# A change to a kernel

A Trainium2 kernel in raw Bass. Each change is traced through the code before it is run; then its result is given, and at the end why.

## The inputs

From the reference program:

~~~python
D_MODEL = 1024
BATCH = 1
SEQ = 2048
DEPTH = 1
N_MIXERS = 2
N_SSM_LAYERS = (DEPTH + N_MIXERS - 1) // N_MIXERS
N_ATTN_LAYERS = DEPTH // N_MIXERS
SSM_EXPAND = 2
SSM_D_INNER = SSM_EXPAND * D_MODEL
SSM_HEAD_DIM = 64
SSM_HEADS = SSM_D_INNER // SSM_HEAD_DIM
SSM_STATE = 128
SSM_GROUPS = 8
SSM_HEADS_PER_GROUP = SSM_HEADS // SSM_GROUPS
SSM_CONV = 4
SSM_CHUNK = 256
SSM_CONV_DIM = SSM_D_INNER + 2 * SSM_GROUPS * SSM_STATE
SSM_IN_DIM = SSM_D_INNER + SSM_CONV_DIM + SSM_HEADS
ATTN_HEADS = 16
ATTN_HEAD_DIM = D_MODEL // ATTN_HEADS
MOBA_BLOCK = 256
MOBA_TOPK = 3
Q_BLOCK = 128
N_EXPERTS = 32
N_EXPERT_GROUPS = 4
EXPERTS_PER_GROUP = N_EXPERTS // N_EXPERT_GROUPS
TOP_K = 2
D_EXPERT = 512
DEEPNORM_ALPHA = (2.0 * DEPTH) ** 0.25
DEEPNORM_BETA = (8.0 * DEPTH) ** -0.25
LN_EPS = 1e-5
RMS_EPS = 1e-5
NEG_INF = -1e30
kernel_name = "hybrid_ssd_moba_grouped_moe_deepnorm"
~~~

The reference program's inputs, by name, type and shape:

~~~text
x: float32 [1, 2048, 1024]
c: float32 [1, 1024]
w_ada: float32 [1, 1024, 6144]
b_ada: float32 [1, 6144]
ln_g: float32 [1, 2, 1024]
ln_b: float32 [1, 2, 1024]
ssm_w_in: float32 [1, 1024, 6176]
ssm_conv_w: float32 [1, 4, 4096]
ssm_conv_b: float32 [1, 4096]
ssm_dt_bias: float32 [1, 32]
ssm_a_log: float32 [1, 32]
ssm_d: float32 [1, 32]
ssm_norm_w: float32 [1, 2048]
ssm_w_out: float32 [1, 2048, 1024]
attn_w_qkv: float32 [0, 1024, 3072]
attn_w_o: float32 [0, 1024, 1024]
w_router: float32 [1024, 32]
b_router: float32 [32]
moe_w_gate: float32 [1, 32, 1024, 512]
moe_w_up: float32 [1, 32, 1024, 512]
moe_w_down: float32 [1, 32, 512, 1024]
~~~

## The kernel

This version passes the check below. Parts that the changes do not touch are left out, as marked.

~~~python
from contextlib import ExitStack
from dataclasses import dataclass
import concourse.bass as bass
from concourse import mybir
F32 = mybir.dt.float32
F32R = mybir.dt.float32r
I32 = mybir.dt.int32
ALU = mybir.AluOpType
ACT = mybir.ActivationFunctionType
AX = mybir.AxisListType
P = 128
D = 1024
SEQ = 2048
KK = D // P
TT = SEQ // P
DI = 2048
GROUPS = 8
# ... lines 18 to 23 left out
SPANS = SEQ // SPAN
SUBS = SPAN // P
STEPS = GROUPS * SPANS
# ... lines 27 to 39 left out
MAXT = 64
NTAB = MAXT + 2
EARLY = 13
# ... lines 43 to 46 left out
def in_loop(i, low=0, high=1 << 30):
    return not isinstance(i, int) or low <= i < high
def constants(nc, k, ctx):
    block = ctx.enter_context(nc.Block())
# ... lines 51 to 73 left out
def clear_semaphores(nc, k):
    with nc.Block() as block:
        @block.gpsimd
        def _(pool):
            for s in k.used:
                pool.sem_clear(s)
def stage(nc, k, build, *args):
    with ExitStack() as semaphores:
        k.used, k.semaphores = [], semaphores
# ... lines 83 to 85 left out
class Tail:
# ... lines 87 to 89 left out
    gt: tuple
# ... lines 91 to 100 left out
def wait_low(eng, o, n):
    if n in BY_POOL:
        eng.wait_ge(o.wo_lo_pool, BY_POOL.index(n) + 1)
    else:
        eng.wait_ge(o.wo_lo, sum(q not in BY_POOL for q in range(n + 1)))
def projection_buffers(k, ctx, first):
    sb, ps, sem = k.makers(ctx)
# ... lines 108 to 113 left out
    o.m1, o.m2 = (sb(n, [P, EARLY * EGROUPS]) for n in "m1 m2".split())
    halves = [sb(n, [P, YTILES // 2, P], F32R) for n in ("yhi1b", "yhi1a", "ylo1b", "ylo1a")]
    o.r, o.h2t, o.h2, o.g1 = sb("r", [P, D]), sb("h2t", [P, KK, P]), sb("h2", [P, D]), sb("g1", [P, D])
# ... lines 117 to 135 left out
    o.a2, o.b2, o.a1, o.b1 = (wraw[q] for q in range(4))
# ... lines 137 to 139 left out
    o.op = [first, [ps(f"op1{n}", [P, 512]) for n in range(2)]]
# ... lines 141 to 143 left out
    (o.wo_scaled, o.wo_hi, o.wo_lo, o.wo_lo_pool, o.y_in, o.hi_done, o.lo_done, o.o_mm, o.adab_in, o.cols_ready,
     o.rows_tr, o.rows_set, o.rows_out) = (sem(n) for n in (
         "wo_scaled wo_hi_done wo_lo_done wo_lo_pool y_in yhi_done ylo_done o_mm adab_in cols_ready "
         "rows_tr rows_set rows_out").split())
    return o
def experts_buffers(k, ctx):
    sb, ps, sem = k.makers(ctx)
    x = Shared()
    x.FQ, x.GU, x.PIECES = FE // P, 4, 6
    E = EXPERTS
    x.nt_i, x.lp_i = sb("nt_i", [P, E], I32), sb("lp_i", [1, 1], I32)
    x.nt, x.end, x.base, x.cmp = (sb(n, [P, E]) for n in "nt end base cmp".split())
    x.slf, x.pf, x.tf = (sb(n, [P, 2 * TT]) for n in "slf pf tf".split())
    x.sl_i, x.p_i, x.t_i = (sb(n, [P, 2 * TT], I32) for n in "sl_i p_i t_i".split())
    x.tok1, x.before = sb("tok1", [P, TT]), sb("before", [P, 1])
# ... lines 159 to 167 left out
    def weights(*names):
        for n in names:
            homes[n] = sb("piece_" + n, [P, 4, 512], F32 if n.startswith("raw") else F32R)
# ... lines 171 to 180 left out
    x.raw, x.hi, x.lo = ([homes[f"{n}{q}"] for q in range(x.PIECES)] for n in ("raw", "hi", "lo"))
# ... lines 182 to 184 left out
    x.hi_done = [sem(f"w_hi_done{q}") for q in range(x.PIECES)]
    x.lo_done = [sem(f"w_lo_done{q}") for q in range(x.PIECES)]
    x.used = [sem(f"w_used{q}") for q in range(x.PIECES)]
    x.g2_in = sem("g2_in")
    return x
def output_buffers(k, ctx):
    sb, _, sem = k.makers(ctx)
# ... lines 192 to 202 left out
    sb("unused16", [P, D])
    w.ya = [sb(f"ya{n}", [P, D]) for n in range(OUT_RING)]
    w.xa = [sb("xa0", [P, D])] + xa
    sb("unused17", [P, D])
# ... lines 207 to 212 stand in the diff
        return k.d["w_gate" if q < 2 else "w_up"][0].rearrange("(kk p) f -> p kk f", p=P)[:, (q % 2) * 4:(q % 2) * 4 + 4, :]
    return k.d["w_down"][0].rearrange("(kk p) f -> p kk f", p=P)[:, :, (q - 4) * 512:(q - 3) * 512]
def mixer_steps(nc, k, first, out):
    with ExitStack() as ctx:
        own, later, own_sems = ExitStack(), ExitStack(), ExitStack()
        stay = k.semaphores
        sb, ps, sem = k.makers(own)
        k.tab = sb("tab", [P, 5, TT * HEADS])
        PIECES = CONV + 2
        RAW = 2
# ... lines 223 to 225 left out
        SLICES, XR, HR = 2 * KK, 4, 5
# ... lines 227 to 230 left out
        with ExitStack() as early:
            lent, _, _ = k.makers(early)
            nv, u, _, _ = (lent(n, [P, GROUPS, SUBS * RH]) for n in "nv u unused0 unused1".split())
# ... lines 234 to 263 left out
        raw = [sb(f"w_raw{r}", [P, KK, P]) for r in range(RAW)]
        wc = [[sb(f"w_{n}{m}", [P, KK, P], F32R) for n in ("hi", "lo")] for m in range(CONV)]
# ... lines 266 to 274 left out
        pj = first
# ... lines 276 to 278 left out
        o = projection_buffers(k, later, first)
        later.close()
        k.semaphores, kept = own_sems, len(k.used)
        k.g1, k.a1, k.b1, k.a2, k.b2 = o.g1, o.a1, o.b1, o.a2, o.b2
        sem = k.semaphore
# ... lines 284 to 287 left out
        small_in, bias_in, bias_one, slice_done, slice_added, wdt_hi_s, wdt_lo_s = (sem(n) for n in (
            "small_in bias_in bias_one slice_done slice_added wdt_hi_s wdt_lo_s").split())
        slice_in = [sem(f"slice_in{n}") for n in range(KK)]
        x_in = [sem(f"x_in{n}") for n in range(XR)]
        full, hm_hi, hm_lo, piece_dt, al_done, dts_done, dt_tr, par_done, v_done, chain, act_chain, ac_mm, end_mm = (
            sem(n) for n in ("full hm_hi hm_lo piece_dt al_done dts_done dt_tr par_done v_done chain act_chain ac_mm "
                             "end_mm").split())
# ... lines 295 to 304 left out
        def heads_of(row):
            return row[:].rearrange("p (g r) -> p g r", g=GROUPS).unsqueeze(2).to_broadcast([P, GROUPS, SUBS, RH])
# ... lines 307 to 309 left out
        c_in, c_th, csr_done, ada_in, ada_done = (sem(n) for n in "c_in c_th csr_done ada_in ada_done".split())
        (w_hi_s, w_lo_s, ac_in, zero_set, zero_out, proj, pj_read, halo, tap, th_done, silu, zmm, zth_done, zs_done,
         xs_tr, b_tr, g_mm, ymm, stmm, yn_tr, xs_out, bs_out, yt_out, diff, seg, ex, gm_done, wt, stm_done, st_done,
         t1_done, y_done, yn_done, sq_done, xdt_done, xend_done, xd_done, y3, gt, ms_done, rs_done) = (
             sem(n) for n in (
                 "w_hi_s w_lo_s ac_in zero_set zero_out proj pj_read halo tap th_done silu zmm zth_done zs_done "
                 "xs_tr b_tr g_mm ymm stmm yn_tr xs_out bs_out yt_out diff seg ex gm_done wt stm_done st_done "
                 "t1_done y_done yn_done sq_done xdt_done xend_done xd_done y3 gt ms_done rs_done").split())
        of_mixer = k.used[kept:]
# ... lines 319 to 328 stand in the diff
        SPG = SUBS * SPANS
        def updates(n):
            return n - n // SPG
        def cols(j, a=0, n=SUBS):
# ... lines 333 to 335 left out
        @block.sync
        def _(sp):
            def piece(n):
# ... lines 339 to 342 left out
                sp.dma_start(raw[n % RAW][:], w_cols[:, :, col:col + P]).then_inc(w_in[n % RAW], 16)
# ... lines 344 to 351 left out
            def rows(i):
# ... lines 353 to 358 left out
                sp.dma_start(dec[:].rearrange("p n t -> p (n t)"),
                             k.acd.rearrange("(i n) t -> i (n t)", i=STEPS)[(i % SPANS) * GROUPS + i // SPANS]
                             .partition_broadcast(P)).then_inc(ac_in, 16)
# ... lines 362 to 379 left out
            def x_piece(p):
# ... lines 381 to 383 left out
                sp.dma_start(xq[p % XR][:], k.d["x_t"][kk * P:(kk + 1) * P, b * SPAN:(b + 1) * SPAN]
                             ).then_inc(x_in[p % XR], 16)
# ... lines 386 to 390 left out
            def load_w(n):
# ... lines 392 to 395 left out
                if n == 6:
                    sp.wait_ge(gt, 2 * LAST)
# ... lines 398 to 400 left out
            def load_y(i, half):
                if 2 * i + half:
                    sp.wait_ge(o.lo_done, 2 * i + half)
                sp.dma_start(o.yraw[:], k.ytd[i][:, half * KK:(half + 1) * KK, :]).then_inc(o.y_in, 16)
            sp.dma_start(csr[:], k.d["c_row"][0].partition_broadcast(P)).then_inc(c_in, 16)
# ... lines 406 to 434 left out
            for i in range(STEPS + 1):
                g, q = i // SPANS, i % SPANS
                if 2 <= i + 1 < STEPS:
                    inputs(i + 1)
                if i == LAST:
# ... lines 440 to 442 left out
                    for h in range(2):
                        sp.wait_ge(y_stored[h], 32 * (STEPS - SPANS + 1))
                    load_y(0, 0)
                if i >= 2:
                    store(i - 2, 1)
                if i == LAST:
                    load_w(3)
                    load_y(0, 1)
                    load_w(4)
                if i < STEPS:
# ... lines 453 to 467 left out
                if i == STEPS:
                    for n in range(11, YTILES):
                        load_w(n)
                    load_y(1, 1)
                if i >= 1:
                    store(i - 1, 0)
                if 1 <= i < STEPS:
                    ada_load(i)
                if i == LAST:
                    load_w(5)
# ... lines 478 to 483 stand in the diff
                sp.wait_ge(y_stored[h], 32 * STEPS)
        @block.gpsimd
        def _(pool):
            def products(j, h):
# ... lines 488 to 505 left out
            def gate(j, h):
# ... lines 507 to 512 left out
                nc.gpsimd.tensor_tensor(x, x, zs[j % 2][:, 2 * h:2 * h + 2], ALU.mult).then_inc(gt, 1)
            def root(j, h):
                part = slice(2 * h, 2 * h + 2)
                pool.wait_ge(sq_done, 4 * j + 2 * h + 2)
                nc.gpsimd.tensor_tensor(ms[:, part], ss[:, part], k.eps[:], ALU.add).then_inc(ms_done, 1)
                pool.wait_ge(ms_done, 2 * j + h + 1)
                nc.gpsimd.tensor_tensor(rs[:, part], ms[:, part], k.negh[:], ALU.pow).then_inc(rs_done, 1)
            def low_w(n):
                pool.wait_ge(o.wo_hi, n + 1)
                nc.gpsimd.tensor_tensor(o.w_lo[n][:], o.wraw[SLOT[n]][:], o.w_hi[n][:].bitcast(F32), ALU.subtract
# ... lines 523 to 525 left out
            for j in range(STEPS):
# ... lines 527 to 537 left out
        @block.tensor
        def _(pe):
# ... lines 540 to 659 left out
            def tile0(n):
                if n == 0:
                    pe.wait_ge(pj_read, 2 * CONV * STEPS)
                pe.wait_ge(o.lo_done, 1 + n // KK)
# ... lines 664 to 670 left out
            def turn_rows():
                pe.wait_ge(o.cols_ready, 3)
                pe.wait_ge(zs_done, 2 * STEPS)
# ... lines 674 to 767 left out
        def _(act):
            def high(n):
# ... lines 770 to 777 left out
                nc.scalar.copy(w_hi[m], raw[n % RAW][:]).then_inc(w_hi_s, 1)
# ... lines 779 to 817 left out
            def squares(j, h):
                act.wait_ge(gt, 2 * j + h + 1)
                if j:
                    act.wait_ge(ms_done, 2 * j + h - 1)
                for a in range(2 * h, 2 * h + 2):
                    nc.scalar.activation(t1[h][:, a % 2], xw[:, a], ACT.Square, scale=0.5 * GW ** -0.5,
                                         accum_out=ss[:, a:a + 1]).then_inc(sq_done, 1)
            def gates(i, h):
                act.wait_ge(zmm, 2 * i + h + 1)
                if i >= 2:
                    act.wait_ge(gt, 2 * (i - 2) + h + 1)
                nc.scalar.activation(zs[i % 2][:, 2 * h:2 * h + 2].rearrange("p a n -> p (a n)"), pz[:], ACT.Tanh,
                                     scale=0.5).then_inc(zth_done, 1)
            def hm_high(b, first, last):
                for p in range(KK * b + first, KK * b + last):
                    kk = p % KK
                    if b != 1:
                        act.wait_ge(x_in[p % XR], 16 * (p // XR + 1))
# ... lines 836 to 862 left out
            def high_w(n):
# ... lines 864 to 868 left out
                elif n < 11:
                    act.wait_ge(zmm, 2 * STEPS)
                elif n == 11:
                    act.wait_ge(tap, 3 * CONV * STEPS)
                elif n == 12:
                    act.wait_ge(ada_done, STEPS)
                elif n == 13:
                    act.wait_ge(silu, CONV * STEPS)
                    act.wait_ge(xs_tr, 2 * STEPS)
                    act.wait_ge(g_mm, STEPS)
                else:
                    act.wait_ge(ymm, SUBS * STEPS)
# ... lines 881 to 887 left out
            def high_y(half, i=0):
                act.wait_ge(o.y_in, 16 * (2 * i + half + 1))
                if i:
                    act.wait_ge(ymm, SUBS * STEPS)
                    act.wait_ge(y_done, 2 * STEPS)
                    act.wait_ge(zero_out, 16 * GROUPS)
                nc.scalar.copy(o.yhi[i][half][:], o.yraw[:]).then_inc(o.hi_done, 1)
            def rows_of_ada():
# ... lines 896 to 898 left out
                act.dma_start(k.adad.rearrange("r (q t) -> (r q) t", t=P), o.turned[0:4 * KK, 0:P]).then_inc(o.rows_out, 16)
# ... lines 900 to 904 left out
            act.dma_start(dtb[:], k.d["dt_bias"].partition_broadcast(P)).then_inc(small_in, 16)
            act.dma_start(al[:], k.d["a_log"].partition_broadcast(P)).then_inc(small_in, 16)
            act.dma_start(k.drow[:], k.d["d_skip"].partition_broadcast(P)).then_inc(small_in, 16)
# ... lines 908 to 1024 left out
        def _(dve):
            def low(n):
                dve.wait_ge(w_hi_s, n + 1)
                nc.vector.tensor_tensor(w_lo[n % PIECES], raw[n % RAW][:], w_hi[n % PIECES].bitcast(F32), ALU.subtract
                                        ).then_inc(w_lo_s, 1)
# ... lines 1030 to 1060 left out
            def segments(i):
                dve.wait_ge(ac_in, 16 * (i + 1))
                nc.vector.tensor_tensor(dec[:], dec[:], k.tab[:, 1, cols(i)].unsqueeze(2)
                                        .to_broadcast([P, SUBS * RH, P]), ALU.subtract).then_inc(diff, 1)
# ... lines 1065 to 1093 left out
            def combine(j, h):
# ... lines 1095 to 1097 left out
                if j:
                    dve.wait_ge(sq_done, 4 * j + 2 * h - 2)
# ... lines 1100 to 1119 left out
            def low_y(half, i=0):
                dve.wait_ge(o.hi_done, 2 * i + half + 1)
                if i and half:
                    dve.wait_ge(sq_done, SUBS * STEPS)
                nc.vector.tensor_tensor(o.ylo[i][half][:], o.yraw[:], o.yhi[i][half][:].bitcast(F32), ALU.subtract
                                        ).then_inc(o.lo_done, 1)
            def ada_columns():
                dve.wait_ge(o.adab_in, 16)
                dve.wait_ge(ada_done, STEPS)
# ... lines 1129 to 1143 left out
            def hm_full(p):
                kk = p % KK
                dve.wait_ge(x_in[p % XR], 16 * (p // XR + 1))
# ... lines 1147 to 1226 left out
            nc.vector.tensor_tensor(wdt_hl[:, :, HEADS:], wdt[:], wdt_hl[:, :, 0:HEADS].bitcast(F32), ALU.subtract
# ... lines 1228 to 1234 left out
            low(2)
            low(3)
            hm_parts(1, 0, KK)
            conv(0, 0)
            low(4)
            gate_by_sigmoid(0, 0)
            low(5)
# ... lines 1242 to 1260 left out
            for i in range(1, STEPS):
                j, here = i - 1, i < STEPS
# ... lines 1263 to 1366 left out
            normed(LAST, 1)
            low_w(15)
            low_y(1, 1)
        out_projection(nc, k, o, x, out_sems, of_mixer, block, first, Tail(
# ... lines 1371 to 1377 stand in the diff
        "row_in mix rb_in p_ready exp_q eq_ready pos_mm chain_q").split())
    (e.wr_in, e.t_done, e.r_done, e.bn_done, e.mv_done, e.ve_done, e.rstd_done, e.nmr_done, e.xn_done, e.xa_out,
     e.ha_done, e.h2_done, e.h2_out, e.tr_done, e.ht_done, e.lg_mm, e.xm_done, e.xa_done, e.x_in) = (sem(n) for n in (
         "wr_in t_done r_done bn_done mv_done ve_done rstd_done nmr_done xn_done xa_out "
         "ha_done h2_done h2_out trh_done ht_done lg_mm xm_done xa_done xo_in").split())
    return e
def out_projection(nc, k, o, x, e, of_mixer, block, first, tail):
# ... lines 1385 to 1390 left out
    position, total = first
    flat = yraw[:].rearrange("p m t -> p (m t)")
    mixed = h2t[:].rearrange("p q t -> p (q t)")
    y_in, hi_done, lo_done, o_mm = o.y_in, o.hi_done, o.lo_done, o.o_mm
    eq = flat[:, 0:NE]
    gs, gh, i1 = (flat[:, (2 * E + n * EGROUPS) * EARLY:(2 * E + (n + 1) * EGROUPS) * EARLY] for n in range(3))
    row_in, mix, rb_in, p_ready, exp_done, eq_ready, pos_mm, chain = (
        e.row_in, e.mix, e.rb_in, e.p_ready, e.exp_done, e.eq_ready, e.pos_mm, e.chain)
    wr_in, t_done, r_done, bn_done, mv_done, ve_done, rstd_done, nmr_done = (
        e.wr_in, e.t_done, e.r_done, e.bn_done, e.mv_done, e.ve_done, e.rstd_done, e.nmr_done)
    xn_done, xa_out, ha_done, h2_done, h2_out, tr_done, ht_done, lg_mm, xm_done, xa_done, x_in = (
        e.xn_done, e.xa_out, e.ha_done, e.h2_done, e.h2_out, e.tr_done, e.ht_done, e.lg_mm, e.xm_done, e.xa_done, e.x_in)
# ... lines 1403 to 1410 left out
    def probs(n):
        return flat[:, 0:n * E] if n == EARLY else flat[:, NE:NE + n * E]
    def others(n):
        return flat[:, n * E:2 * n * E] if n == EARLY else flat[:, NE + n * E:NE + 2 * n * E]
    @block.sync
    def _(sp):
        def load_y(i, half):
            sp.wait_ge(lo_done, 2 * i + half)
            sp.dma_start(yraw[:], k.ytd[bass.ds(i, 1)].rearrange("a p m t -> (a p) m t")
                         [:, half * HALF:(half + 1) * HALF, :]).then_inc(y_in, 16)
# ... lines 1421 to 1426 stand in the diff
            if in_loop(i, 1):
# ... lines 1428 to 1442 stand in the diff
        loop(sp, step)
        sp.wait_ge(o_mm, 2 * TT)
        for q in range(x.PIECES):
            sp.dma_start(x.raw[q][:], first_weights(k, q)).then_inc(x.loaded[q], 16)
        sp.wait_ge(xm_done, TT)
        sp.dma_start(x.g2[:], k.adad[3].partition_broadcast(P)).then_inc(x.g2_in, 16)
    @block.gpsimd
    def _(pool):
        def step(i, b):
            pool.wait_ge(ve_done, i + 1)
            nc.gpsimd.tensor_tensor(rstd[:], ve[:], k.negh[:, 0:1], ALU.pow).then_inc(rstd_done, 1)
            pool.wait_ge(xn_done, i + 1)
            pool.wait_ge(ha_done, i + 1)
            nc.gpsimd.tensor_tensor(r[:], r[:], k.a1[:], ALU.mult).then_inc(xm_done, 1)
            pool.wait_ge(xm_done, i + 1)
            nc.gpsimd.tensor_tensor(r[:], r[:], k.b1[:], ALU.add).then_inc(xa_done, 1)
            if not in_loop(i, 2) and in_loop(i, 1):
# ... lines 1460 to 1469 stand in the diff
            q = 0
            for yp, wp in ((yhi, w_hi), (yhi, w_lo), (ylo, w_hi)):
                for m in range(YTILES):
                    mm = nc.tensor.matmul(op[b][n][:], yp[b][m // HALF][:, m % HALF, :], wp[m][:, n * 512:(n + 1) * 512],
# ... lines 1474 to 1476 left out
        def turn(j):
# ... lines 1478 to 1480 left out
            else:
                pe.wait_ge(*tail.y_done)
# ... lines 1483 to 1487 left out
        def logits(j):
            pe.wait_ge(ht_done, 2 * (j + 1))
            if not in_loop(j, 1):
                pe.wait_ge(wr_in, 16)
            if isinstance(j, int) and j >= EARLY:
                pe.wait_ge(p_ready, 1)
            for kk in range(KK):
                mm = nc.tensor.matmul(lgP[:, bass.ds(j * EXPERTS, EXPERTS)], h2t[:, kk, :], wr[:, kk, :],
                                      start=kk == 0, stop=kk == KK - 1)
            mm.then_inc(lg_mm, 1)
        def step(i, b):
            here, before = in_loop(i, 0, TT), in_loop(i, 1, TT + 1)
            if not in_loop(i, 1):
                return
            if not in_loop(i, 2):
                pe.wait_ge(*tail.yt_out)
                pe.wait_ge(*tail.gm_done)
            if here:
                pe.wait_ge(lo_done, 2 * (i + 1))
# ... lines 1507 to 1509 left out
            if isinstance(i, int) and i == TT:
                rank(0, EARLY)
            behind = isinstance(i, int) and i in (1, TT - 1)
            if before and not behind:
# ... lines 1514 to 1522 stand in the diff
            if t0 == 0:
                pe.wait_ge(t_done, 2 * (TT - 1))
                nc.tensor.matmul(position[:], k.below[:], eq, start=True, stop=False, skip_group_check=True)
            else:
# ... lines 1527 to 1538 left out
        rank(EARLY, TT)
    @block.scalar
    def _(act):
        def split_half(i, b, half):
            act.wait_ge(y_in, 16 * (2 * i + half + 1))
            if half == 0 and in_loop(i, 2):
                act.wait_ge(o_mm, 2 * (i - 1))
            nc.scalar.copy(yhi[b][half][:], yraw[:]).then_inc(hi_done, 1)
        def split(i, b):
            for half in range(2):
# ... lines 1549 to 1554 stand in the diff
                act.wait_ge(h2_done, j + 1)
                if in_loop(j, 1, TT):
                    act.wait_ge(h2_out, 16 * j)
                act.dma_start(k.h2d[bass.ds(j * P, P), :], h2[:]).then_inc(h2_out, 16)
                if isinstance(j, int) and j == TT - 1:
                    first_high(0)
                    first_high(1)
                if in_loop(j, 1, TT):
                    act.wait_ge(lg_mm, j)
                if isinstance(j, int) and j == TT - 2:
                    power(0, EARLY)
                if not in_loop(j, 1):
                    act.wait_ge(*tail.y_stored[1])
                for n in range(2):
                    act.wait_ge(tr_done, 2 * j + n + 1)
                    nc.scalar.copy(h2t[:, 4 * n:4 * n + 4, :].rearrange("p q t -> p (q t)"), tp[n][:]
# ... lines 1571 to 1581 stand in the diff
            nc.scalar.copy(x.hi[q][:], x.raw[q][:]).then_inc(x.hi_done[q], 1)
        def power(r, n):
            act.wait_ge(p_ready, r + 1)
# ... lines 1585 to 1592 stand in the diff
            dve.wait_ge(hi_done, 2 * i + half + 1)
            nc.vector.tensor_tensor(ylo[b][half][:], yraw[:], yhi[b][half][:].bitcast(F32), ALU.subtract
                                    ).then_inc(lo_done, 1)
        def low(i, b):
            for half in range(2):
                low_half(i, b, half)
        def mix_rows():
            for y in tail.y_stored:
                dve.wait_ge(*y)
            dve.wait_ge(*tail.ymm)
            dve.wait_ge(*tail.yn_tr)
            dve.wait_ge(row_in, 16 * 5)
            nc.vector.tensor_tensor(mixed, k.a2[:], k.b1[:], ALU.mult).then_inc(mix, 1)
            dve.wait_ge(mix, 1)
            nc.vector.tensor_tensor(k.b2[:], k.b2[:], mixed, ALU.add).then_inc(mix, 1)
            nc.vector.tensor_tensor(k.a2[:], k.a2[:], k.a1[:], ALU.mult).then_inc(mix, 1)
            dve.wait_ge(mix, 3)
            for v in (k.a1, k.b1):
                nc.vector.tensor_scalar(v[:], v[:], ALPHA, None, ALU.mult).then_inc(mix, 1)
            dve.wait_ge(mix, 5)
        def tile(j, jb):
# ... lines 1614 to 1616 left out
            for n in range(2):
                dve.wait_ge(o_mm, 2 * j + n + 1)
                nc.vector.tensor_tensor(h2[:, n * 512:(n + 1) * 512], op[jb][n][:],
                                        k.g1[:, n * 512:(n + 1) * 512], ALU.mult).then_inc(t_done, 1)
            dve.wait_ge(x_in, 16 * (j + 1))
            dve.wait_ge(t_done, 2 * (j + 1))
            nc.vector.scalar_tensor_tensor(out=r[:], in0=r[:], scalar=ALPHA, in1=h2[:], op0=ALU.mult,
                                           op1=ALU.add).then_inc(r_done, 1)
            dve.wait_ge(r_done, j + 1)
# ... lines 1626 to 1631 left out
            nc.vector.tensor_scalar(ve[:], mv[:, 1:2], EPS, None, ALU.add).then_inc(ve_done, 1)
            dve.wait_ge(rstd_done, j + 1)
            nc.vector.scalar_tensor_tensor(out=nmr[:], in0=mv[:, 0:1], scalar=-1.0, in1=rstd[:], op0=ALU.mult,
                                           op1=ALU.mult).then_inc(nmr_done, 1)
            dve.wait_ge(xn_done, j + 1)
            nc.vector.tensor_tensor(h2[:], r[:], k.a2[:], ALU.mult).then_inc(ha_done, 1)
# ... lines 1638 to 1651 stand in the diff
            count[0] += 1
            ins.then_inc(chain, 1)
            dve.wait_ge(chain, count[0])
        def over(ap, n, m):
# ... lines 1656 to 1669 left out
        def choose(r, t0, n):
            dve.wait_ge(lg_mm, t0 + n)
            if r == 0:
                dve.wait_ge(rb_in, 16)
                dve.wait_ge(lo_done, 2 * TT)
# ... lines 1675 to 1680 left out
            a1, a2, ix, sums, hot = (t[:, 0:g4] for t in (m1, m2, i1, gs, gh))
            link(v.tensor_tensor(rows(p, E), rows(lgP[:, part], E), along(rb[:], n, E), ALU.add))
            link(v.tensor_reduce(m, rows(p, E), AX.X, ALU.max))
            v.tensor_tensor(rows(p, E), rows(p, E), over(m, n, E), ALU.subtract).then_inc(p_ready, 1)
# ... lines 1685 to 1688 left out
            first_max(rows(p, EPG), a1, g4, EPG, ix, rows(oh1, EPG))
            link(v.scalar_tensor_tensor(out=pm, in0=oh1, scalar=-4.0, in1=p, op0=ALU.mult, op1=ALU.add))
            first_max(rows(pm, EPG), a2, g4, EPG, ix, rows(oh2, EPG))
            link(v.tensor_tensor(sums, a1, a2, ALU.add))
# ... lines 1693 to 1698 left out
            for a, g in ((a1, ga), (a2, gb)):
# ... lines 1700 to 1705 left out
        def first_low(q):
            dve.wait_ge(x.hi_done[q], 1)
            nc.vector.tensor_tensor(x.lo[q][:], x.raw[q][:], x.hi[q][:].bitcast(F32), ALU.subtract
                                    ).then_inc(x.lo_done[q], 1)
        loop(dve, step, 1)
        first_low(0)
        first_low(1)
# ... lines 1713 to 1719 stand in the diff
    E = EXPERTS
    nt_i, lp_i, nt, end, base, cmp = x.nt_i, x.lp_i, x.nt, x.end, x.base, x.cmp
    slf, pf, tf, sl_i, p_i, t_i, tok1, before, te = x.slf, x.pf, x.tf, x.sl_i, x.p_i, x.t_i, x.tok1, x.before, x.te
    cand, pm, marks = th[:], a[:], x.marks
    lanes = [[t[:].rearrange("p (t q) -> p t q", q=P) for t in pair] for pair in (xg, ye)]
    xp = first
    position, total = first
    gp, up, hp, yp = x.gp, x.up, x.hp, x.yp
    loaded, hi_done, lo_done, used = x.loaded, x.hi_done, x.lo_done, x.used
    sem = k.semaphore
    ids_ready, ids_mm, lanes_done, marks_done, te_done, te_mm, table_ready, chain = (sem(n) for n in (
        "ids_ready ids_mm lanes_done marks_done te_done te_mm table_ready chain_d").split())
    x_in = [sem(f"xg_in{b}") for b in range(2)]
    ye_out = [sem(f"ye_out{b}") for b in range(2)]
    (ix_ready, x_tr, xt_hi_done, xt_lo_done, th_done, a_done, h_done, h_tr, ht_hi_done, ht_lo_done, ye_done) = (
        sem(n) for n in ("ix_ready x_tr xt_hi_done xt_lo_done the_done a_done h_done h_tr ht_hi_done ht_lo_done "
                         "ye_done").split())
    def loop(eng, step):
        eng.wait_ge(table_ready, 1)
        last = eng.value_load(k.last_pair[0:1, 0:1], min_val=TT - 1, max_val=MAXT // 2 - 1)
        step(0, 0)
        step(1, 1)
        with eng.Fori(1, last + 1) as q:
            step(2 * q, 0)
            step(2 * q + 1, 1)
        return last
    @block.sync
    def _(sp):
        def load(t, pieces):
# ... lines 1749 to 1753 left out
            for q in pieces:
                if q < GU:
                    w = k.d["w_gate" if q < 2 else "w_up"][bass.ds(e, 1)]
                    w = w.rearrange("e (kk p) f -> p (e kk) f", p=P)[:, (q % 2) * 4:(q % 2) * 4 + 4, :]
                else:
                    w = k.d["w_down"][bass.ds(e, 1)]
                    w = w.rearrange("e (kk p) f -> p (e kk) f", p=P)[:, :, (q - GU) * 512:(q - GU + 1) * 512]
                if in_loop(t, 1):
                    sp.wait_ge(lo_done[q], t)
                    sp.dma_start(raw[q][:], w, cond=fresh > 0).then_inc(loaded[q], 16)
                else:
                    sp.dma_start(raw[q][:], w).then_inc(loaded[q], 16)
        def step(t, b):
            load(t + 1, range(GU))
            if in_loop(t, 1):
                load(t, range(GU, PIECES))
        sp.wait_ge(x_in[0], 16)
        sp.wait_ge(ids_mm, 1)
        for row, source in ((w.lng, k.d["ln_g"][1]), (w.lnb, k.d["ln_b"][1])):
            sp.dma_start(row[:], source.partition_broadcast(P)).then_inc(w.row_in, 16)
        sp.wait_ge(arrived.xa_out, 16 * TT)
        sp.dma_start(w.xa[0][:], k.xad[0]).then_inc(w.xa_in[0], 16)
        last = loop(sp, step)
        for n in range(1, OUT_RING):
            if n % 2:
                sp.wait_ge(lo_done[(n - 1) // 2], 2 * last + 3)
                sp.sem_inc(k.passed, 1)
            sp.dma_start(w.xa[n][:], k.xad[n]).then_inc(w.xa_in[n], 16)
    def low_part(eng, v, q, t):
        if in_loop(t, 1):
            eng.wait_ge(used[q], t)
        eng.wait_ge(hi_done[q], t + 1)
        v.tensor_tensor(lo[q][:], raw[q][:], hi[q][:].bitcast(F32), ALU.subtract).then_inc(lo_done[q], 1)
    @block.gpsimd
    def _(pool):
        def fetch(t, b):
            if in_loop(t, 2):
                pool.wait_ge(x_tr, 2 * (t - 1))
                pool.sem_inc(k.passed, 1)
            nc.gpsimd.tensor_copy(ix[b][:], k.ids[:, bass.ds(t, 1)]).then_inc(ix_ready, 1)
            pool.wait_ge(ix_ready, t + 1)
            pool.sem_inc(k.passed, 1)
            nc.gpsimd.indirect_dma_start(out=xg[b][:], out_offset=None, in_=k.h2d[:],
                                         in_offset=bass.IndirectOffsetOnAxis(ap=ix[b][:], axis=0)
                                         ).then_inc(x_in[b], 16)
        def step(t, b):
            fetch(t + 2, b)
            low_part(pool, nc.gpsimd, 3, t + 1)
            if in_loop(t, 1):
                low_part(pool, nc.gpsimd, 5, t)
        pool.wait_ge(arrived.h2_out, 16 * TT)
        pool.wait_ge(ids_ready, 1)
        pool.sem_inc(k.passed, 1)
        fetch(0, 0)
        fetch(1, 1)
        last = loop(pool, step)
        for b in range(2):
            pool.wait_ge(x_in[b], 16 * (last + 2))
            pool.sem_inc(k.passed, 1)
        for b in range(2):
            pool.wait_ge(ye_out[b], 16 * (last + 1))
            pool.sem_inc(k.passed, 1)
    @block.tensor
    def _(pe):
        def turn(t, b):
            pe.wait_ge(x_in[b], 16 * (t // 2 + 1))
# ... lines 1820 to 1826 left out
        def products(acc, l_hi, l_lo, first, q, start, stop):
            for kk in range(4):
                for n, (l, r) in enumerate(((l_hi, lo[q]), (l_hi, hi[q]), (l_lo, hi[q]))):
                    mm = nc.tensor.matmul(acc[:], l[:, first + kk, :], r[:, kk, :], start=start and kk == 0 and n == 0,
                                          stop=stop and kk == 3 and n == 2)
            mm.then_inc(used[q], 1)
        def down(t):
            pe.wait_ge(ht_lo_done, t + 1)
            for n in range(2):
                pe.wait_ge(lo_done[GU + n], t + 1)
# ... lines 1837 to 1841 left out
                products(yp[n], ht_hi, ht_lo, 0, GU + n, True, True)
        def step(t, b):
# ... lines 1844 to 1846 left out
            for q in range(GU):
                pe.wait_ge(lo_done[q], t + 1)
# ... lines 1849 to 1866 left out
        pe.wait_ge(te_done, 1)
        for n in range(2):
            mm = nc.tensor.matmul(yp[1][0:1, n * P:(n + 1) * P], te[:, n:n + 1], k.ident[:], start=True, stop=True)
        mm.then_inc(te_mm, 1)
# ... lines 1871 to 1876 stand in the diff
            act.wait_ge(loaded[q], 16 * (t + 1))
            if in_loop(t, 1):
                act.wait_ge(used[q], t)
            nc.scalar.copy(hi[q][:], raw[q][:]).then_inc(hi_done[q], 1)
        def xt_high(t):
            for n in range(2):
                act.wait_ge(x_tr, 2 * t + n + 1)
                if n == 0 and in_loop(t, 1):
                    act.wait_ge(used[GU - 1], t)
# ... lines 1886 to 1890 left out
        def step(t, b):
            high_part(0, t + 1)
            act.wait_ge(used[1], t + 1)
# ... lines 1894 to 1896 left out
            for q in range(1, GU):
                high_part(q, t + 1)
            xt_high(t + 1)
            if in_loop(t, 1):
                high_part(GU, t)
            act.wait_ge(h_tr, t + 1)
            if in_loop(t, 1):
                act.wait_ge(used[PIECES - 1], t)
            nc.scalar.activation(ht_hi[:].rearrange("p q t -> p (q t)"), hp[:], ACT.Copy, scale=0.5
                                 ).then_inc(ht_hi_done, 1)
            if in_loop(t, 1):
                high_part(GU + 1, t)
                store(t - 1, 1 - b)
        act.wait_ge(arrived.xa_out, 16 * TT)
        act.wait_ge(arrived.h2_out, 16 * TT)
        xt_high(0)
        last = loop(act, step)
        store(2 * last + 1, 1)
        for b in range(2):
            act.wait_ge(ye_out[b], 16 * (last + 1))
            act.sem_inc(k.passed, 1)
    @block.vector
    def _(dve):
        def xt_low(t):
            for n in range(2):
                dve.wait_ge(xt_hi_done, 2 * t + n + 1)
                if n == 0 and in_loop(t, 1):
                    dve.wait_ge(used[GU - 1], t)
                part = [v[:, 4 * n:4 * n + 4, :].rearrange("p q t -> p (q t)") for v in (xt_lo, xt_hi)]
                nc.vector.tensor_tensor(part[0], xp[n][:], part[1].bitcast(F32), ALU.subtract
                                        ).then_inc(xt_lo_done, 1)
        def result(t, b, n):
            if n == 0 and in_loop(t, 2):
                dve.wait_ge(ye_out[b], 16 * (t // 2))
            dve.wait_ge(used[GU + n], t + 1)
            nc.vector.tensor_tensor(ye[b][:, n * 512:(n + 1) * 512], yp[n][:], g2[:, n * 512:(n + 1) * 512],
                                    ALU.mult).then_inc(ye_done, 1)
        def step(t, b):
            low_part(dve, nc.vector, 0, t + 1)
# ... lines 1936 to 1940 left out
            low_part(dve, nc.vector, 1, t + 1)
            low_part(dve, nc.vector, 2, t + 1)
            dve.wait_ge(a_done, t + 1)
            dve.wait_ge(used[GU - 1], t + 1)
            if in_loop(t, 1):
                dve.wait_ge(h_tr, t)
            nc.vector.tensor_tensor(h[:], a[:], up[:], ALU.mult).then_inc(h_done, 1)
# ... lines 1948 to 1954 stand in the diff
            if in_loop(t, 1):
                dve.wait_ge(used[PIECES - 1], t)
            nc.vector.scalar_tensor_tensor(out=ht_lo[:].rearrange("p q t -> p (q t)"), in0=hp[:], scalar=0.5,
                                           in1=ht_hi[:].rearrange("p q t -> p (q t)").bitcast(F32),
                                           op0=ALU.mult, op1=ALU.subtract).then_inc(ht_lo_done, 1)
        count = [0]
# ... lines 1961 to 1975 left out
        link(v.tensor_tensor(base[:], end[:], nt[:], ALU.subtract))
# ... lines 1977 to 1991 left out
        for c in range(2):
# ... lines 1993 to 1996 left out
            if c:
                dve.wait_ge(arrived.xa_done, TT)
# ... lines 1999 to 2004 left out
        link(v.tensor_scalar(before[:], k.tok[:, 0:1], -1.0, None, ALU.add))
        link(v.tensor_scalar(cmp[:], end[:], before[:], None, ALU.is_le))
        link(v.tensor_reduce(te[:, 1:2], cmp[:], AX.X, ALU.add))
        link(v.tensor_scalar(te[:], te[:], float(E - 1), None, ALU.min))
# ... lines 2009 to 2019 stand in the diff
        dve.wait_ge(x.g2_in, 16)
# ... lines 2021 to 2034 stand in the diff
    @block.sync
    def _(sp):
        def load(i):
            sp.wait_ge(r_done, i - R + 1)
            sp.dma_start(xa[i % R][:], k.xad[i]).then_inc(xa_in[i % R], 16)
        for i in range(TT):
            sp.wait_ge(o_done, i + 1)
            sp.dma_start(out[i * P:(i + 1) * P, :], o[i % 2][:]).then_inc(stored[i % 2], 16)
            if i + R < TT:
                load(i + R)
        for b in range(2):
            sp.wait_ge(stored[b], 16 * TT // 2)
    @block.gpsimd
    def _(pool):
        def fetch(i):
            if i >= R:
                pool.wait_ge(ms_done, i - R + 1)
                pool.sem_inc(k.passed, 1)
            for slots, y, arrived in ((k.slot_a, ya, ya_in), (k.slot_b, yb, yb_in)):
# ... lines 2054 to 2068 stand in the diff
            s = i % R
            act.wait_ge(ya_in[s], 16 * (i // R + 1))
            nc.scalar.activation(ya[s][:], ya[s][:], ACT.Copy, scale=k.gate_a[:, i:i + 1]).then_inc(mg_done, 1)
        def squares(i):
            act.wait_ge(nm_done, i + 1)
            if i >= 1:
                act.wait_ge(sq_done, i)
            if i >= 2:
                act.wait_ge(ve_done, i - 1)
            nc.scalar.activation(sq[:], r[i % 2][:], ACT.Square, bias=nmean[i % 2][:],
                                 accum_out=spread[i % 2][:]).then_inc(sq_done, 1)
# ... lines 2080 to 2084 left out
    @block.vector
    def _(dve):
        def experts_summed(i):
            s = i % R
            dve.wait_ge(mg_done, i + 1)
            dve.wait_ge(yb_in[s], 16 * (i // R + 1))
            nc.vector.scalar_tensor_tensor(out=ya[s][:], in0=yb[s][:], scalar=k.gate_b[:, i:i + 1], in1=ya[s][:],
                                           op0=ALU.mult, op1=ALU.add).then_inc(ms_done, 1)
        def summed(i):
            s, b = i % R, i % 2
            dve.wait_ge(ms_done, i + 1)
            dve.wait_ge(xa_in[s], 16 * (i // R + 1))
            if i >= 2:
                dve.wait_ge(og_done, i - 1)
                dve.wait_ge(nm_done, i - 1)
            nc.vector.tensor_tensor_reduce(out=r[b][:], in0=ya[s][:], in1=xa[s][:], scale=1.0, scalar=0.0,
                                           op0=ALU.add, op1=ALU.add, accum_out=total[b][:]).then_inc(r_done, 1)
            dve.wait_ge(r_done, i + 1)
            nc.vector.tensor_scalar(nmean[b][:], total[b][:], -1.0 / D, None, ALU.mult).then_inc(nm_done, 1)
        def variance(i):
            dve.wait_ge(sq_done, i + 1)
            if i:
                dve.wait_ge(rstd_done, i)
            nc.vector.tensor_scalar(ve[:], spread[i % 2][:], 1.0 / D, EPS, ALU.mult, ALU.add).then_inc(ve_done, 1)
        def normed(i):
            b = i % 2
            dve.wait_ge(nm_done, i + 1)
            if i >= 2:
                dve.wait_ge(stored[b], 16 * (i // 2))
            nc.vector.scalar_tensor_tensor(out=o[b][:], in0=r[b][:], scalar=nmean[b][:], in1=lng[:], op0=ALU.add,
                                           op1=ALU.mult).then_inc(og_done, 1)
        def finished(i):
            dve.wait_ge(og_done, i + 1)
            dve.wait_ge(rstd_done, i + 1)
            nc.vector.scalar_tensor_tensor(out=o[i % 2][:], in0=o[i % 2][:], scalar=rstd[i % 2][:], in1=lnb[:],
                                           op0=ALU.mult, op1=ALU.add).then_inc(o_done, 1)
        experts_summed(0)
        summed(0)
        dve.wait_ge(row_in, 32)
# ... lines 2124 to 2131 left out
class Kit:
    def __init__(self, nc, d, ctx):
        self.nc, self.d, self.ctx = nc, d, ctx
        self.used, self.semaphores = [], ctx
# ... lines 2136 to 2142 left out
        self.adad = scratch("ada_rows_d", (4, D))
        self.ysd = scratch("expert_out", (MAXT * P, D))
        sb, _, sem = self.makers(ctx)
# ... lines 2146 to 2175 left out
    def makers(self, ctx):
        nc = self.nc
        return (lambda name, shape, dt=F32: ctx.enter_context(nc.sbuf_tensor(name, shape, dt)),
                lambda name, shape: ctx.enter_context(nc.psum_tensor(name, shape, F32)),
                self.semaphore)
    def semaphore(self, name):
        self.used.append(self.semaphores.enter_context(self.nc.semaphore(name)))
        return self.used[-1]
def program(nc, d, out, stop=9):
    with ExitStack() as ctx:
# ... lines 2186 to 2188 left out
        with ExitStack() as ctx2:
            _, ps, _ = k.makers(ctx2)
            first = [ps(f"op0{n}", [P, 512]) for n in range(2)]
            stage(nc, k, mixer_steps, first, out)
    return k
def laid_out(inputs):
# ... lines 2195 to 2202 left out
    r = {
        "x": a["x"][0], "x_t": a["x"][0].T, "w_ada_t": a["w_ada"][0].T, "c_row": a["c"],
        "b_ada_cols": a["b_ada"][0].reshape(6 * KK, P).T,
        "ln_g": a["ln_g"][0], "ln_b": a["ln_b"][0], "w_in": a["ssm_w_in"][0], "conv_par": par,
# ... lines 2207 to 2225 left out
~~~

## The check

Each version is built for the chip and then run in the instruction-level simulator with its race detector on. The run must end, and the outputs must be finite and agree with the reference within bounds. A version can fail by a data race, a semaphore race, a deadlock, NaN or inf, wrong values, a read of memory that it has not written, or a refusal by the build. The simulator fills memory that was never written with NaN and refuses most reads of bytes that still belong to an earlier tile. The race detector takes semaphore waits and drains, with what follows from them, as order. Queue order serves between TensorE's matmuls and transposes, except in the row-tile case below; on another engine it does not order a compute instruction's write after an earlier compute instruction's read, whatever the distance. It also counts as data races, when nothing orders them, two engines on one PSUM bank and 32-partition quadrant, reads included; two matmuls from different row tiles of one tiling mode into one bank and quadrant; and two Pool instructions in which different Q7 cores both read or both write the same 16 partitions, the cores being counted from each operand's start partition. A wait on an engine's compute instruction covers its earlier compute instructions. Most reads of SBUF or PSUM bytes last written under another tensor's name are refused, padding included.

## Change 1, to the kernel above

~~~diff
--- before.py
+++ after.py
@@ -207,6 +207,7 @@
     w.yb = [sb(f"yb{n}", [P, D]) for n in range(OUT_RING)]
     w.xa_in = [sem(f"xa_in{n}") for n in range(OUT_RING)]
     w.row_in = sem("row2_in")
+    w.o_done = sem("o_done")
     return w
 def first_weights(k, q):
     if q < 4:
@@ -319,10 +320,15 @@
         k.semaphores = stay
         out_sems = projection_semaphores(k)
         own_sems.close()
+        of_projection = [s for s in k.used if s not in of_mixer]
+        k.used = of_projection
         of_experts = ExitStack()
         x = experts_buffers(k, of_experts)
         of_experts.close()
+        k.used = []
         w = output_buffers(k, ctx)
+        w.used = k.used
+        k.used = of_projection
         block = ctx.enter_context(nc.Block())
         w_cols = k.d["w_in"].rearrange("(kk p) n -> p kk n", p=P)
         LAST = STEPS - 1
@@ -478,6 +484,13 @@
                     load_y(1, 0)
                     for n in range(6, 11):
                         load_w(n)
+            sp.wait_ge(o.rows_out, 16)
+            sp.wait_ge(gt, 2 * STEPS)
+            sp.dma_start(k.g1[:], k.adad[0].partition_broadcast(P)).then_inc(out_sems.row_in, 16)
+            for row, source, piece_low in ((k.b2, k.adad[1], 12), (k.a1, k.d["ln_g"][0], 13),
+                                           (k.b1, k.d["ln_b"][0], 14), (k.a2, k.adad[2], 15)):
+                wait_low(sp, o, piece_low)
+                sp.dma_start(row[:], source.partition_broadcast(P)).then_inc(out_sems.row_in, 16)
             store(LAST, 1)
             sp.wait_ge(zero_out, 16 * GROUPS)
             for h in range(2):
@@ -1371,7 +1384,7 @@
             ymm=(ymm, SUBS * STEPS), yn_tr=(yn_tr, 2 * STEPS), y_done=(y_done, 2 * STEPS), gt=(gt, 2 * STEPS),
             yt_out=(yt_out, 2 * STEPS), gm_done=(gm_done, STEPS),
             y_stored=[(y, 32 * STEPS) for y in y_stored]))
-        experts(nc, k, x, o, w, block, first, out_sems, out)
+        experts(nc, k, x, o, w, block, first, out_sems, out, of_projection)
 def projection_semaphores(k):
     e, sem = Shared(), k.semaphore
     e.row_in, e.mix, e.rb_in, e.p_ready, e.exp_done, e.eq_ready, e.pos_mm, e.chain = (sem(n) for n in (
@@ -1421,6 +1434,8 @@
         def step(i, b):
             if in_loop(i, 1, TT - 1):
                 load_y(i + 1, 0)
+            if in_loop(i, 1) and not in_loop(i, 2):
+                load_y(i + 1, 1)
             if not in_loop(i, 1):
                 sp.wait_ge(*tail.ymm)
                 sp.wait_ge(*tail.y_stored[0])
@@ -1428,15 +1443,8 @@
                 sp.wait_ge(xa_out, 16 * i)
             sp.dma_start(r[:], k.d["x"].rearrange("(a p) n -> a p n", p=P)[bass.ds(i, 1)]
                          .rearrange("a p n -> (a p) n")).then_inc(x_in, 16)
-            if in_loop(i, 1, TT - 1):
+            if in_loop(i, 2, TT - 1):
                 load_y(i + 1, 1)
-        sp.wait_ge(o.rows_out, 16)
-        sp.wait_ge(*tail.gt)
-        sp.dma_start(k.g1[:], k.adad[0].partition_broadcast(P)).then_inc(row_in, 16)
-        for row, src, last in ((k.b2, k.adad[1], 12), (k.a1, k.d["ln_g"][0], 13), (k.b1, k.d["ln_b"][0], 14),
-                               (k.a2, k.adad[2], 15)):
-            wait_low(sp, o, last)
-            sp.dma_start(row[:], src.partition_broadcast(P)).then_inc(row_in, 16)
         sp.wait_ge(*tail.y_done)
         sp.dma_start(wr[:], k.d["w_router"].rearrange("(kk p) e -> p kk e", p=P)).then_inc(wr_in, 16)
         sp.dma_start(rb[:], k.d["b_router"].partition_broadcast(P)).then_inc(rb_in, 16)
@@ -1460,10 +1468,6 @@
                 for s in of_mixer:
                     pool.sem_clear(s)
         loop(pool, step)
-        for q in (3, 5):
-            pool.wait_ge(x.hi_done[q], 1)
-            nc.gpsimd.tensor_tensor(x.lo[q][:], x.raw[q][:], x.hi[q][:].bitcast(F32), ALU.subtract
-                                    ).then_inc(x.lo_done[q], 1)
     @block.tensor
     def _(pe):
         def products(b, n):
@@ -1514,9 +1518,11 @@
                 turn(i - 1)
             if here:
                 products(b, 1)
+            if isinstance(i, int) and i == EARLY + 2:
+                logits(EARLY)
             if behind:
                 turn(i - 1)
-            if before:
+            if before and not (isinstance(i, int) and i == EARLY + 1):
                 logits(i - 1)
         def rank(t0, t1):
             pe.wait_ge(eq_ready, 1 if t0 == 0 else 2)
@@ -1549,6 +1555,8 @@
                 split_half(i, b, half)
         def step(i, b):
             j = i - 1
+            if in_loop(i, 1) and not in_loop(i, 2):
+                split(i + 1, 1 - b)
             if in_loop(j, 0, TT):
                 act.wait_ge(nmr_done, j + 1)
                 nc.scalar.activation(r[:], r[:], ACT.Identity, bias=nmr[:], scale=rstd[:]).then_inc(xn_done, 1)
@@ -1571,11 +1579,11 @@
                                    ).then_inc(ht_done, 1)
                 if isinstance(j, int) and j == TT - 1:
                     power(1, TT - EARLY)
+                    first_high(2)
                     first_high(3)
-                    first_high(2)
                 act.wait_ge(xa_done, j + 1)
                 act.dma_start(k.xad[bass.ds(j, 1)].rearrange("a p n -> (a p) n"), r[:]).then_inc(xa_out, 16)
-            if in_loop(i, 1, TT - 1):
+            if in_loop(i, 2, TT - 1):
                 split(i + 1, 1 - b)
         def first_high(q):
             act.wait_ge(x.loaded[q], 16)
@@ -1585,8 +1593,8 @@
             p = probs(n)
             nc.scalar.activation(p, p, ACT.Exp).then_inc(exp_done, 1)
         loop(act, step, 1)
+        first_high(4)
         first_high(5)
-        first_high(4)
     @block.vector
     def _(dve):
         def low_half(i, b, half):
@@ -1638,14 +1646,15 @@
             dve.wait_ge(ha_done, j + 1)
             nc.vector.tensor_tensor(h2[:], h2[:], k.b2[:], ALU.add).then_inc(h2_done, 1)
         def step(i, b):
+            if in_loop(i, 1) and not in_loop(i, 2):
+                low(i + 1, 1 - b)
+                mix_rows()
             if in_loop(i, 1):
                 tile(i - 1, 1 - b)
             if isinstance(i, int) and i == TT - 1:
                 choose(0, 0, EARLY)
-            if in_loop(i, 1, TT - 1):
+            if in_loop(i, 2, TT - 1):
                 low(i + 1, 1 - b)
-            if not in_loop(i, 1):
-                mix_rows()
         count = [0]
         v = nc.vector
         def link(ins):
@@ -1713,7 +1722,7 @@
         choose(1, EARLY, TT - EARLY)
         first_low(2)
         dve.wait_ge(pos_mm, 2)
-def experts(nc, k, x, o, w, block, first, arrived, out):
+def experts(nc, k, x, o, w, block, first, arrived, out, behind):
     FQ, GU, PIECES = x.FQ, x.GU, x.PIECES
     raw, hi, lo, ix, xg, ye, g2 = x.raw, x.hi, x.lo, x.ix, x.xg, x.ye, x.g2
     xt_hi, xt_lo, ht_hi, ht_lo, th, a, h = x.xt_hi, x.xt_lo, x.ht_hi, x.ht_lo, x.th, x.a, x.h
@@ -1871,6 +1880,9 @@
         turn(0, 0)
         last = loop(pe, step)
         down(2 * last + 1)
+        pe.wait_ge(w.o_done, 3)
+        for s in behind:
+            pe.sem_clear(s)
     @block.scalar
     def _(act):
         def high_part(q, t):
@@ -1948,7 +1960,8 @@
             xt_low(t + 1)
             if in_loop(t, 1):
                 result(t - 1, 1 - b, 0)
-            low_part(dve, nc.vector, GU, t)
+            if in_loop(t, 1):
+                low_part(dve, nc.vector, GU, t)
             if in_loop(t, 1):
                 result(t - 1, 1 - b, 1)
             dve.wait_ge(ht_hi_done, t + 1)
@@ -2009,11 +2022,14 @@
         v.tensor_tensor(te[:, 1:2], te[:, 0:1], te[:, 1:2], ALU.not_equal).then_inc(te_done, 1)
         link(v.tensor_scalar(lp_i[:], end[0:1, E - 1:E], -1.0, None, ALU.add))
         link(v.tensor_scalar(k.last_pair[0:1, :], lp_i[:], 1, None, ALU.arith_shift_right))
+        low_part(dve, nc.vector, 3, 0)
+        low_part(dve, nc.vector, 4, 0)
         dve.wait_ge(ids_mm, 1)
         v.tensor_scalar(k.ids[:], yp[0][:, 0:NTAB], -1.0, 0.0, ALU.add, ALU.max).then_inc(ids_ready, 1)
         dve.wait_ge(te_mm, 1)
         link(v.tensor_copy(k.tile_expert[0:1, :], yp[1][0:1, 0:NTAB]))
         v.tensor_copy(k.fresh[0:1, :], yp[1][0:1, P:P + NTAB]).then_inc(table_ready, 1)
+        low_part(dve, nc.vector, 5, 0)
         xt_low(0)
         for c, slots in enumerate((k.slot_a, k.slot_b)):
             link(v.tensor_copy(slots[:], sl_i[:, c * TT:(c + 1) * TT]))
@@ -2021,14 +2037,16 @@
         last = loop(dve, step)
         for n in range(2):
             result(2 * last + 1, 1, n)
+    k.used = w.used
     output(nc, k, w, block, out)
 def output(nc, k, w, block, out):
     R = OUT_RING
     lng, lnb, ya, yb, xa, r, o, sq = w.lng, w.lnb, w.ya, w.yb, w.xa, w.r, w.o, w.sq
     total, nmean, spread, rstd, ve = w.total, w.nmean, w.spread, w.rstd, w.ve
     sem = k.semaphore
-    (mg_done, ms_done, r_done, nm_done, sq_done, ve_done, rstd_done, og_done, o_done) = (
-        sem(n) for n in "mg_done msum_done r2_done nm_done sq2_done ve2s rstd2s og_done o_done".split())
+    (mg_done, ms_done, r_done, nm_done, sq_done, ve_done, rstd_done, og_done) = (
+        sem(n) for n in "mg_done msum_done r2_done nm_done sq2_done ve2s rstd2s og_done".split())
+    o_done = w.o_done
     ya_in, yb_in = ([sem(f"{n}{s}") for s in range(R)] for n in ("ya_in", "yb_in"))
     xa_in, row_in = w.xa_in, w.row_in
     stored = [sem(f"stored{b}") for b in range(2)]
@@ -2054,15 +2072,15 @@
                 nc.gpsimd.indirect_dma_start(out=y[i % R][:], out_offset=None, in_=k.ysd[:],
                                              in_offset=bass.IndirectOffsetOnAxis(ap=slots[:, i:i + 1], axis=0)
                                              ).then_inc(arrived[i % R], 16)
-        for i in range(R):
+        for i in range(R // 2):
             fetch(i)
         for i in range(TT):
             pool.wait_ge(ve_done, i + 1)
             if i >= 2:
                 pool.wait_ge(o_done, i - 1)
             nc.gpsimd.tensor_tensor(rstd[i % 2][:], ve[:], k.negh[:, 0:1], ALU.pow).then_inc(rstd_done, 1)
-            if i + R < TT:
-                fetch(i + R)
+            if i + R // 2 < TT:
+                fetch(i + R // 2)
     @block.scalar
     def _(act):
         def scaled(i):
~~~

### Trace

1. The hunks in order.
- `output_buffers`: creates `w.o_done`.
- List handling: `of_projection`, `w.used` and `k.used` are split.
- Mixer SP: row DMAs into `k.g1, k.b2, k.a1, k.b1, k.a2` now stand before `store(LAST, 1)`.
- `experts` call: passes `of_projection`.
- Projection SP: `load_y(2, 1)` is ahead of x tile 1; the old row DMAs are gone.
- Projection Pool: the low parts 3 and 5 are gone.
- Projection PE: `logits(13)` moves from i=14 to i=15.
- Projection ACT: `split(2)` comes first at i=1; `first_high` order is 2,3 and 4,5.
- Projection DVE: `low(2)`, then `mix_rows()`, then tile 0 at i=1.
- Experts PE: clears `behind` after `o_done` 3.
- Experts DVE: low parts 3, 4 and 5 for t=0 stand before the loop; the t=0 low part 4 in `step` is gone.
- Output: `o_done` comes from `w`; Pool prefetches R//2 tiles.

2. Which semaphores are in `behind`? `k.used = of_projection` binds the same list object, so `experts_buffers` appends `loaded`, `hi_done`, `lo_done`, `used` and `g2_in` to it. The output buffers' semaphores go to a fresh list. `k.used = of_projection` then makes `experts` append its own semaphores. At the end `k.used = w.used` sends the output semaphores to the other list. `of_mixer` is filtered out and is cleared by Pool in projection step 1. The output uses `w.xa_in`, `w.row_in` and `w.o_done`, all in the second list, so PE clears no live output semaphore.

3. Can a wait on a cleared semaphore still be pending at `o_done` 3? `finished(2)` needs `rstd_done` 3, so Pool is past its `x_in` and `ye_out` waits. It also needs `mg_done` 3, so ACT is past `ye_out`. DVE itself is past its expert waits. For SP, `normed(2)` waits `stored[0]` at `16 * (2 // 2)` = 16. That DMA is issued only after SP has passed every `lo_done[...]` wait of the xa loop. This is exactly why 3 is enough.

4. Can an increment still arrive after the clear? The last gather increments are held by `pool.wait_ge(x_in[b], 16 * (last + 2))`. The last loads of pieces 0 to 3 are held by `high_part` at t+1. `ye_out` is waited by Pool and ACT. The last `used[5]` is waited by DVE in `result(2 * last + 1, 1, 1)`, which covers earlier matmuls. The trailing low parts of DVE and Pool precede their own `og_done` and `rstd_done` instructions. `g2_in`, `row_in`, `wr_in`, `rb_in` and `xa_out` all have full waits. The clear is ordered.

5. Pool's clear of `of_mixer` at i=1 follows `ve_done` 2. Tile 1 of DVE needs x tile 1, which SP loads after `xa_out` 16, so ACT is past its `tail.y_stored[1]` wait of j=0. DVE has passed `mix_rows()` at its step 1. PE passed `yt_out` and `gm_done` before tile 1's products. SP passed its tail waits in step 0. The later place of `mix_rows` is still before the clear.

6. Row DMAs: does waiting before `store(LAST, 1)` close a cycle? All w loads, up to 15, and `load_y(1, 1)` are issued at i=STEPS or before. DVE's `low_w(15)` follows `normed(LAST, 1)`; ACT's printed wait for 14 and 15 is `ymm`. `rows_out` rests on the ada rows, `cols_ready` and `zs_done`. None of the printed producers needs the last store. Lines 881 to 887 are left out and give no verdict.

7. Are the rows' homes free? `a2, b2, a1, b1` are `wraw[0..3]`, and each DMA keeps its `wait_low` for the same piece as before. `k.g1` keeps `rows_out` and `gt` at 2*STEPS but loses the earlier `y_stored` waits on SP. The address of g1 and what it shares is in left-out lines. What shows is that r waits `ymm` and `y_stored[0]`, and `mix_rows`, which writes the h2t bytes, waits both stores, while g1's explicit wait was `gt`, Pool's read of `zs`. No printed line puts g1 under the y staging. The five increments reach 80 and only `16 * 5` is waited, so no partial count is used.

8. Projection step 1 by hand. SP issues `load_y(2, 0)` after `lo_done` 4. ACT waits `y_in` 80 and `o_mm` 2; the mixer's tile 0 supplies 2, so PE is finished with `yhi[0]`. `hi_done` becomes 5, DVE's `low(2)` gives `lo_done` 5, and SP issues `load_y(2, 1)`. The other half gives 6. Only after issuing `load_y(2, 1)` does SP wait `xa_out` 16 for x tile 1. DVE does not wait for tile 0 before `low(2)`, and ACT's `split(2)` needs no `nmr_done`. There is no cycle. From i=2 the order is the former one.

9. `mix_rows` before tile 0: `mixed` is h2t, and ACT writes h2t only after `tr_done`, which follows `h2_done` of tile 0. Pool's use of a1 and b1 follows `xn_done` and `ha_done`. The rewritten rows are complete at `mix` 5.

10. PE at i=14 now issues products and `turn(13)` without logits. ACT at j=13 needs `lg_mm` 13, given by `logits(12)` at i=13. At i=15 the products need `lo_done` 32, given by DVE at step 14. Then `logits(13)` waits `p_ready` 1. DVE's tile 14 needs `o_mm` 30, already issued at PE i=14, and `choose(0, 0, 13)` needs `lg_mm` 13. It reads lgP and raises `p_ready`. `logits(13)` gives `lg_mm` 14, which releases ACT j=14 for `power` and h2t. `turn(14)` and `logits(14)` follow. h2t is intact for `logits(13)` because ACT waits `lg_mm` 14 before overwriting it. PE and DVE do not meet on the lgP bank.

11. Low parts. `lo_done[3]` and `lo_done[5]` get their first increment from DVE. Pool's next for piece 3 waits `used[3]` 1, which PE raises only after `lo_done[3]` 1, so no wait can be met by the wrong increment. Piece 4 gets one before the loop and then one for each t≥1, total 2*last+2 as before. All raw pieces are loaded by SP, and ACT's `hi_done` 3, 4 and 5 come before `xt_high(0)`, so `low_part(..., 5, 0)` does not block. The operands are SBUF fp32 and fp32r as before.

12. Pool lost its waits on `hi_done` 3 and 5. Its first gather now follows `ids_ready`, after DVE's wait on `hi_done[4]`, which stands behind ACT's whole projection loop. The early write of `lo[4]` no longer stands behind ACT's `xa_out` wait. Whether piece lo4 shares bytes with r is in lines 159 to 180. The printed code already wrote pieces 3 and 5 at the projection's end without that wait. Piece 4's own address is not printed, so this remains a risk, not a finding.

13. Pool in output fetches 0..R//2-1 and then i+R//2, covering 0..15 once. `fetch` keeps `ms_done` i-R+1 for ring reuse. That wait is now already far behind. The `lo_done` indices in SP's xa loop allow R about 8 at most (piece 4 never reaches 2*last+3), so the lookahead is about four tiles at most. R itself is left out.

14. The printed lines show no cycle, unordered clear or miscounted wait. The riskiest new access is PE's clear during output, closed by `dve.wait_ge(stored[b], 16 * (i // 2))` at i=2. The remaining doubt is address sharing of g1 and lo4, which would be a data race. The forecast is a pass.

Verdict before the run: it passes the check (chance of passing: 77 in 100).

### Result

The version failed with a semaphore race.

~~~text
SemaphoreRace: Pool (I-20786) drains, which waits for semaphore $185  to reach 384, the software DGE's count for the DMAs it queued on it, but the semaphore is at 0 after being decremented or cleared by PE (I-19682) without a dma_reset: on hardware Pool is still waiting (dma_reset the semaphore before clearing it).
~~~

## Trying a fix

Pool's drain I-20786 wants $185 at 384, the total of Pool's own DMAs on it, but PE's clear I-19682 left 0. 384 is 24 increments of 16. `fetch` raises each `xg_in` semaphore `last + 2` times, so `last` is 22; `ya_in` and `yb_in` cannot pass 256 and are not in `behind`. The second `k.used = of_projection` put the `xg_in` pair into `behind`, and the new `pe.sem_clear(s)` clears it. Pool's waits for `16 * (last + 2)` make the increments complete, but its later drain reads the count again. The pair must therefore keep its value through that drain. Creating it under `w.used`, like the output gathers' semaphores, does this; PE still clears the others. No other printed Pool DMA raises a semaphore in `behind`.

~~~diff
--- before.py
+++ after.py
@@ -1739,5 +1739,7 @@
     ids_ready, ids_mm, lanes_done, marks_done, te_done, te_mm, table_ready, chain = (sem(n) for n in (
         "ids_ready ids_mm lanes_done marks_done te_done te_mm table_ready chain_d").split())
+    k.used = w.used
     x_in = [sem(f"xg_in{b}") for b in range(2)]
+    k.used = behind
     ye_out = [sem(f"ye_out{b}") for b in range(2)]
     (ix_ready, x_tr, xt_hi_done, xt_lo_done, th_done, a_done, h_done, h_tr, ht_hi_done, ht_lo_done, ye_done) = (
~~~

Both gather semaphores now stay at their full count until Pool's drain, and likely go with the output semaphores in the stage's final clear, as they did before the change. No semaphore is added and no order moves. `behind` is the same list as before, so later names still reach it. What remains is a left-out Pool DMA on another cleared semaphore, or a wrong value that the stopped run had not yet compared. Chance of passing: 86 in 100.

The patched version passed the check.

The run confirms that sparing the gather pair removes the reported race and that no second fault appears; the patched version was not run on a chip. The patch cures the fault and gives up only PE's early clear of two semaphores. "The pair must therefore keep its value" is too strong: the message also allows a `dma_reset` before the clear. No printed line shows the drain I-20786 or names $185; that it is one of the pair is read from the count 384 and borne out by the passing run. That the stage clears the pair later is a guess at left-out lines, marked as likely.

## Why change 1 failed

By the checker's message alone, landed increments and passed waits do not free a software DGE semaphore: a later Pool drain asks for the queued total. Before the change PE cleared nothing here, so the count stood. On hardware, the message says, Pool would still be waiting. No chip run is shown, so harm there is unsettled.

The trace in hindsight. Step 4 went wrong: its "The clear is ordered" is false for the `xg_in` pair. It closed the clear with "The last gather increments are held by `pool.wait_ge(x_in[b], 16 * (last + 2))`", assuming that a semaphore is free once its increments have landed and every printed wait on it has passed. It did not ask which DMA path feeds each cleared semaphore, or whether a software DGE queue keeps its own count. Step 3 made the same mistake: Pool is past its explicit `x_in` waits at `o_done` 3, but by the message a Pool drain still waits on that semaphore, so "This is exactly why 3 is enough" is false for `x_in`.

Step 2 had already put the semaphores of `experts` in `behind`. Among them `x_in` is incremented by `nc.gpsimd.indirect_dma_start`, and Pool goes on issuing gathers in the output while another engine, PE, clears the pair. No `dma_reset` stands beside `pe.sem_clear(s)`. That much was printed; the drain's rule came with the message.

Step 14 called this clear the riskiest access and closed it with `dve.wait_ge(stored[b], 16 * (i // 2))`, which does not order the clear after Pool's later drain. Its "no ... unordered clear" falls with step 4. It then placed the remaining doubt on address sharing of g1 and lo4; neither the failing run nor the run of the patched version reported either.

To carry over. When a change clears or decrements semaphores before the kernel's end, list those that Pool-issued DMAs increment. By this checker's message, such a semaphore needs a `dma_reset` before the clear, or must keep its count until Pool's later drain is over, because that drain still expects the full queued count even after every explicit wait has passed.
